# A change to a kernel

A Trainium2 kernel in raw Bass. Each change is traced through the code before it is run; then its result is given, and at the end why.

## The inputs

From the reference program:

~~~python
D_MODEL = 1024
BATCH = 1
SEQ = 512
DEPTH = 2
GRID_W = 64
CTX_LEN = 256
D_MIX = D_MODEL
N_GROUPS_MIX = 4
GROUP_W = D_MIX // N_GROUPS_MIX
D_FF = 4 * D_MODEL
NORM_EPS = 1e-6
GN_EPS = 1e-5
CONV_K = 31
CONV_NORM_GROUPS = 4
RW_HEAD = 64
RW_HEADS = GROUP_W // RW_HEAD
RW_DECAY_LORA = 64
RW_A_LORA = 64
RW_GATE_LORA = 128
RW_LNX_EPS = 64e-5
POOL_WINDOWS = (2, 4, 8, 16)
POOL_CH = GROUP_W // len(POOL_WINDOWS)
MLA_HEADS = 4
MLA_NOPE = 64
MLA_ROPE = 32
MLA_V = 64
MLA_Q_RANK = 256
MLA_KV_RANK = 128
ROPE_BASE = 10000.0
Q_BLOCK = 128
N_CONV_IN = 2 * GROUP_W
N_POOL_IN = GROUP_W
N_Q_IN = MLA_Q_RANK
N_RW_IN = 3 * GROUP_W + RW_GATE_LORA + 2 * RW_DECAY_LORA + 2 * RW_A_LORA
N_KV_IN = MLA_KV_RANK + MLA_ROPE
OFF_POOL = N_CONV_IN
OFF_Q = OFF_POOL + N_POOL_IN
OFF_RW = OFF_Q + N_Q_IN
OFF_KV = OFF_RW + N_RW_IN
P_IN = OFF_KV + N_KV_IN
RW_R = 0
RW_K = GROUP_W
RW_V = 2 * GROUP_W
RW_G = 3 * GROUP_W
RW_W = RW_G + RW_GATE_LORA
RW_A = RW_W + 2 * RW_DECAY_LORA
~~~

The reference program's inputs, by name, type and shape:

~~~text
x: float32 [1, 512, 1024]
c: float32 [1, 1024]
ctx: float32 [1, 256, 1024]
c_ctx: float32 [1024]
ada_w: float32 [2, 1024, 6144]
ada_b: float32 [2, 6144]
norm1_g: float32 [2, 1024]
norm2_g: float32 [2, 1024]
w_in: float32 [2, 1024, 2336]
w_out: float32 [2, 1024, 1024]
conv_dw: float32 [2, 31, 256]
conv_db: float32 [2, 256]
conv_gn_g: float32 [2, 256]
conv_gn_b: float32 [2, 256]
conv_pw: float32 [2, 256, 256]
pool_w: float32 [2, 4, 64, 64]
pool_scale: float32 [2, 256]
rw_mu_prev: float32 [2, 1152]
rw_mu_next: float32 [2, 1152]
rw_w0: float32 [2, 2, 256]
rw_w2: float32 [2, 2, 64, 256]
rw_a0: float32 [2, 2, 256]
rw_a2: float32 [2, 2, 64, 256]
rw_g2: float32 [2, 128, 256]
rw_kk: float32 [2, 256]
rw_ka: float32 [2, 256]
rw_rk: float32 [2, 4, 64]
rw_lnx_g: float32 [2, 256]
rw_lnx_b: float32 [2, 256]
mla_qn_g: float32 [2, 256]
mla_wuq: float32 [2, 256, 384]
mla_kvn_g: float32 [2, 128]
mla_wukv: float32 [2, 128, 512]
mlp_w1: float32 [2, 1024, 4096]
mlp_w2: float32 [2, 4096, 1024]
final_g: float32 [1024]
~~~

## The kernel

This version passes the check below. Parts that the changes do not touch are left out, as marked.

~~~python
from contextlib import ExitStack
import numpy as np
import concourse.bass as bass
from concourse import mybir
F32 = mybir.dt.float32
F32R = mybir.dt.float32r
U32 = mybir.dt.uint32
ALU = mybir.AluOpType
ACT = mybir.ActivationFunctionType
AX_X = mybir.AxisListType.X
P = 128
D = 1024
KT = D // P
CTX, LAT = 256, 512
TOK = CTX + LAT
# ... lines 16 to 18 left out
C = 64
# ... lines 20 to 23 left out
NOPE, ROPE = 64, 32
QD = NOPE + ROPE
# ... lines 26 to 31 stand in the diff
SPL = 2
NORM_EPS, GN_EPS, LNX_EPS = 1e-6, 1e-5, 64e-5
C1 = float(-0.5 * np.exp(-0.5))
SCALE = float(QD) ** -0.5
T = TOK * 4
OFF_POOL, OFF_Q, OFF_RW, OFF_KV = 512, 768, 1024, 2176
IN_UNITS = ([(("q", i), OFF_Q + P * i) for i in range(2)] + [(("kv", 0), OFF_KV), (("rope", 0), OFF_KV + P)]
# ... lines 39 to 44 left out
    at, n = {}, 0
    for name, width in names:
        at[name] = n
# ... lines 48 to 53 left out
VEC_L = columns(VEC)
# ... lines 55 to 63 left out
class Steps:
    def __init__(self):
        self.n = 0
    def up(self):
        self.n += 1
        return 1
class Signal:
    def __init__(self, sem, keys):
        self.sem, self.at = sem, {k: n + 1 for n, k in enumerate(keys)}
class Slots:
    def __init__(self, tensor, full, free):
        self.tensor, self.sem_full, self.sem_free, self.n, self.at = tensor, full, free, 0, {}
    def claim(self, key):
        self.at[key] = self.n
        self.n += 1
        return self.slot(key)
    def slot(self, key):
        return self.tensor[:, self.at[key] % 2, :]
    def reused(self, key):
        return self.at[key] >= 2
    def use(self, key):
        return self.at[key] // 2 + 1
    def full(self, key):
        return self.sem_full[self.at[key] % 2]
    def free(self, key):
        return self.sem_free[self.at[key] % 2]
# ... lines 90 to 104 left out
def rwkv_schedule():
    order = front(0) + [("v", 0)]
    for i in range(4):
        chain, other = scan(i), front(i + 1) if i < 3 else []
        for n, step in enumerate(other):
# ... lines 110 to 114 left out
        if i % 2:
            order.append(("post", i // 2))
        if i == 1:
            order.append(("v", 1))
# ... lines 119 to 125 stand in the diff
        base = (nc.sbuf_base + 31) // 32 * 32
        class Region:
            def __init__(self, offset):
                self.o = offset
            def __call__(self, name, shape, dt=F32):
                size = (int(np.prod(shape[1:])) * 4 + 31) // 32 * 32
                assert self.o + size <= nc.sbuf_usable_end, (name, self.o + size)
                t = nc.alloc_sbuf_tensor_at(name, shape, dt, offset=self.o)
                self.o += size
                return t
        R = Region(base)
        actH, actL, act_at = [], [], []
        for g in range(4):
            act_at.append(R.o)
            actH.append(R(f"act_hi{g}", [P, 2, TOK], F32R))
            actL.append(R(f"act_lo{g}", [P, 2, TOK], F32R))
        raw = R("raw_weights", [P, RAW, KT, P])
        whi = R("weights_hi", [P, SPL, KT, P], F32R)
        wlo = R("weights_lo", [P, SPL, KT, P], F32R)
# ... lines 145 to 151 stand in the diff
        stat = R("softmax_stats", [P, 4, HEADS * TOK // P])
        z_at = R.o
        zt = R("z_tiles", [P, 7, TOK])
        zv = R("z_v", [P, 2, TOK + 2 * C])
        free0 = R.o
# ... lines 157 to 168 stand in the diff
        q_sb = R("q_low_rank", [P, 2, TOK])
        ckv = R("kv_low_rank", [P, TOK])
        krope = R("k_rope", [P, TOK])
        ltmp = R("low_rank_tmp", [P, TOK])
        lrin = R("low_rank_rinv", [P, TOK])
        cs = R("cos_sin", [P, 2, LAT])
# ... lines 175 to 189 stand in the diff
        R = Region(act_at[2])
        acc = R("conv_normed", [P, 2, TOK])
        ptmp = R("pool_tmp", [P, PWID])
        R = Region(free0)
# ... lines 194 to 209 left out
        R = Region(stat_at)
        SP = R("rw_s_decayed", [P, C])
        PC = R("rw_p_end", [P, 2, NC])
        R = Region(act_at[1] + T)
# ... lines 214 to 219 left out
        psB = es.enter_context(nc.psum_tensor("psB", [P, 2, 1024], F32))
        A = Slots(psA, [sem("a0_full"), sem("a1_full")], [sem("a0_free"), sem("a1_free")])
        B = Slots(psB, [sem("b0_full"), sem("b1_full")], [sem("b0_free"), sem("b1_free")])
        V = lambda l, name, i=0, n=1: vec[:, l * VEC_L["end"] + VEC_L[name] + i:][:, 0:n]
        DR = lambda name, i=0, n=1: der[:, DER[name] + i:DER[name] + i + n]
        K = lambda name, n, i=0: cst[:, CST[name] + i:CST[name] + i + n]
        ident, ones, bones = K("ident", P), K("ones", P), K("bones", P)
# ... lines 227 to 229 left out
        PSC = 256
        first = lambda l: 0 if l == 0 else CTX
# ... lines 232 to 238 stand in the diff
        ada_after = lambda l, j: ADA_AFTER.get(j, 0) if l == 0 else 0
        for g in range(GROUPS):
            for j in range(UPG):
                units += [("split", "mlp")] + [("ada", 1)] * ada_after(0, j)
        units += [("split", u[0]) for u in IN_UNITS] + [("split", "out")] * 8
        mlp0[1] = len(units)
        units += [("split", "mlp")] * (UPG * GROUPS)
        split_no, unit_of_split, n = {}, [], 0
        for i, (kind, _) in enumerate(units):
# ... lines 248 to 250 left out
        ada_no = {i: k for k, i in enumerate(i for i, u in enumerate(units) if u[0] == "ada")}
# ... lines 252 to 254 left out
        c_in = sem("constants_in")
        mix_in = sem("mixing_constants_in")
        rw_in = sem("rwkv_constants_in")
        x_in = sem("x_loaded")
        x_kept = sem("x_kept")
        out_done = sem("out_stored")
# ... lines 261 to 266 stand in the diff
        norms = [(l, n) for l in ls for n in (1, 2)] + [(DEPTH, 0)]
        nk = [(n, k) for n in norms for k in range(KT)]
# ... lines 269 to 271 left out
        rms = Signal(sem("rms_ready"), norms)
        mod_ready = Signal(sem("modulated"), nk[:-KT])
        act_hi = Signal(sem("act_hi_ready"), nk[:-KT])
        act_lo = Signal(sem("act_lo_ready"), nk[:-KT])
# ... lines 276 to 331 left out
        def _(pe):
# ... lines 333 to 344 left out
            def linear(n, key, c0, hi=H, lo=L, plus=0, slots=0, each=None):
                dst = A.claim(key)
                if A.reused(key):
# ... lines 348 to 360 stand in the diff
                    if B.reused(("norm", key)):
                        pe.wait_ge(B.free(("norm", key)), B.use(("norm", key)) - 1)
                pe.wait_ge(sq_ready.sem, sq_ready.at[key, k])
                m = span(B.slot(("norm", key)), ones, sq[:, k % 2, :], k == 0, k == KT - 1, c0)
                m.then_inc(sq_used.sem if k < KT - 1 else B.full(("norm", key)), 1)
            def small(pool, key, c0, pairs, part=slice(0, P)):
                dst = pool.claim(key)
                if pool.reused(key):
                    pe.wait_ge(pool.free(key), pool.use(key) - 1)
                for i, (lhsT, rhs) in enumerate(pairs):
# ... lines 371 to 406 stand in the diff
                pe.wait_ge(lr_sq.sem, lr_sq.at[l, 2])
                small(B, (l, "kvstat"), 0, [(ones, kT[:, 0, :])])
# ... lines 409 to 635 left out
                pe.wait_ge(y_lo.sem, y_lo.at[l, 1])
# ... lines 637 to 676 stand in the diff
            cp = lambda o, i, **k: act.activation(o, i, ACT.Copy, **k)
            def split_hi(n, plus=0, i_plus=0):
                i = unit_of_split[n]
                act.wait_ge(w_in[i % RAW], 16 * (i // RAW + 1) + i_plus)
                act.activation(whi[:, n % SPL], raw[:, i % RAW], ACT.Copy).then_inc(w_hi, 1)
            def ahead(n, key, plus=0, i_plus=0, last=False):
                act.wait_ge(A.full(key), A.use(key) + plus)
# ... lines 684 to 691 left out
            def norm_root(key, c0):
                act.wait_ge(B.full(("norm", key)), B.use(("norm", key)))
                src = B.slot(("norm", key))
                act.activation(rinv[:, c0:], src[:, PSC + c0:], ACT.Sqrt, scale=1.0 / D, bias=NORM_EPS)\
                    .then_inc(rms.sem, 1)
            def operand_hi(key, c0):
                for k in range(KT):
# ... lines 699 to 707 stand in the diff
                for k in range(KT):
                    if l == 0:
                        act.wait_ge(x_in, 16)
                    else:
                        key = (0, "mlp", 0, 8 + k)
# ... lines 713 to 718 stand in the diff
                    act.wait_ge(x_kept, 16)
                nz = 0
                for name, i in (u[0] for u in IN_UNITS):
# ... lines 722 to 734 left out
                    elif name == "z":
                        if nz >= 2:
                            act.wait_ge(z_mixed.sem, z_mixed.at[l, z_order[nz - 2]])
                        cp(wa[:, nz % 2, :], src[:, PSC:])
                        act.activation(z_of(i), src[:, PSC:], ACT.Identity, scale=DR("c0", i)).then_inc(A.free(key), 1)
                        nz += 1
                    elif name == "cg":
                        act.activation(wb[:, i, c0:], src[:, PSC + c0:], ACT.Tanh, scale=0.5).then_inc(A.free(key), 1)
                    elif name == "pool":
# ... lines 744 to 747 left out
                        cp(pp[:, i, PL:PL + LAT], src[:, PSC + CTX:]).then_inc(A.free(key), 1)
# ... lines 749 to 754 left out
                act.activation(ltmp[:, :], src[:, PSC:], ACT.Sqrt, scale=1.0 / P, bias=NORM_EPS).then_inc(lr_rms.sem, 1)
# ... lines 756 to 766 left out
                def softmax(i):
                    e = PSC + (CTX if au[l][i][1] < CTX // P else TOK)
                    act.wait_ge(rowmax.sem, rowmax.at[l, i])
                    act.activation(wa[:, i % 2, 0:e - PSC], psA[:, A.at[(l, "s", i)] % 2, PSC:e], ACT.Exp,
                                           scale=SCALE, bias=stat[:, 1, i:i + 1], accum_out=stat[:, 2, i:i + 1])\
# ... lines 772 to 800 left out
                for i in range(2):
                    act.wait_ge(conv_pre.sem, conv_pre.at[l, i])
                    act.activation(q_sb[:, i, c0:], acc[:, i, c0:], ACT.Tanh).then_inc(conv_th.sem, 1)
# ... lines 804 to 814 left out
                act.activation(zt[:, 5, :], zt[:, 5, :], ACT.Tanh).then_inc(l_lora.sem, 1)
                act.activation(zt[:, 4, c0:], zt[:, 4, c0:], ACT.Tanh, scale=0.5).then_inc(g_th.sem, 1)
                for what, i, *rest in RW:
                    j, d, p = i // 2, i % 2, i % 2
                    un, n_ = (l, j, d), rest[0] if rest else 0
                    if what == "kk":
                        if j:
                            act.wait_ge(prep.sem, prep.at[l, 0, 1])
                        act.activation(nkk[:, :], zt[:, 2 + j, :], ACT.Square, scale=V(l, "kk", j)).then_inc(kk_sq.sem, 1)
# ... lines 824 to 841 left out
                    elif what == "prep" and n_ == 0:
                        act.wait_ge(cum.sem, cum.at[un])
                        act.activation(b[:, 2, :], b[:, 1, :], ACT.Exp, scale=C1).then_inc(exps.sem, 1)
                        act.activation(b3[:, p, :], b[:, 1, :], ACT.Exp, scale=-C1).then_inc(exps.sem, 1)
                    elif what == "prep" and n_ == 1:
                        act.wait_ge(dk.sem, dk.at[un])
                        act.activation(b[:, 0, :], b[:, 0, :], ACT.Exp, scale=C1).then_inc(exps.sem, 1)
# ... lines 849 to 854 left out
                    elif what == "t" and n_:
                        act.wait_ge(A.full((un, "t", n_)), A.use((un, "t", n_)))
                        cp(Tc[:, :, :], chunks(A.slot((un, "t", n_))[:, PSC:])).then_inc(A.free((un, "t", n_)), 1)
# ... lines 858 to 871 left out
                act.wait_ge(A.free((l, "out", KT - 1)), A.use((l, "out", KT - 1)))
# ... lines 873 to 878 stand in the diff
                        done = 8 * (l * GROUPS + g0) + j + 1
                        act.wait_ge(A.full(key), A.use(key) + 8 * g)
                        src = A.slot(key)
                        if j < 8:
                            if j >= 2:
                                act.wait_ge(A.free((l, "mlp", g0, j - 2)), A.use((l, "mlp", g0, j - 2)) + 8 * g)
# ... lines 885 to 907 left out
        def _(dve):
            step = Steps()
            tt, ts, stt = dve.tensor_tensor, dve.tensor_scalar, dve.scalar_tensor_tensor
            def derive(l):
# ... lines 912 to 914 left out
                ts(DR("nkk", 0, 2), V(l, "kk", 0, 2), -1.0, None, ALU.mult)
                ts(DR("s1", 0, 2), V(l, "ka", 0, 2), 0.5, None, ALU.mult)
                ts(DR("s2", 0, 2), V(l, "ka", 0, 2), -0.5, 1.0, ALU.mult, ALU.add)
                ts(DR("hg", 0, 2), V(l, "cgg", 0, 2), 0.5, None, ALU.mult)
# ... lines 919 to 940 stand in the diff
                    tt(tb[:, k % 2, c0:], x[:, k, c0:], rinv[:, c0:], ALU.mult).then_inc(vector_step, step.up())
                    dve.wait_ge(vector_step, step.n)
                    for s_, t0, tn in reversed(segs(c0)):
                        i = ts(hb[:, k % 2, t0:t0 + tn], tb[:, k % 2, t0:t0 + tn], DR(name, 2 * k + s_),
                               mods[:, l, 8 * shift + k, s_:s_ + 1], ALU.mult, ALU.add)
                    i.then_inc(mod_ready.sem, 1)
            def add_gated(l, src, m, gate, c0, key):
                for s_, t0, tn in reversed(segs(c0)):
                    i = stt(x[:, m, t0:t0 + tn], src[:, PSC + t0:PSC + t0 + tn], mods[:, l, 8 * gate + m, s_:s_ + 1],
                            x[:, m, t0:t0 + tn], ALU.mult, ALU.add)
                i.then_inc(A.free(key), 1)
# ... lines 952 to 975 stand in the diff
                        for o, s_, t in ((1, 0, CTX - 1), (CTX + 1, CTX, LAT - 1)):
                            k = stt(z[:, o:o + t], p[:, s_:s_ + t], V(l, "mup", i), z[:, o:o + t], ALU.mult, ALU.add)
                        k.then_inc(vector_step, step.up())
                        nz += 1
# ... lines 980 to 983 left out
                    elif name == "cg":
                        dve.wait_ge(A.free(key), A.use(key))
                        ts(wb[:, i, c0:], wb[:, i, c0:], 0.5, 0.5, ALU.mult, ALU.add).then_inc(vector_step, step.up())
                    elif name == "cv":
# ... lines 988 to 992 left out
                        if l == 0:
                            tt(u_sb[:, i, 15:15 + CTX], src[:, PSC:PSC + CTX], wb[:, i, 0:CTX], ALU.mult)
# ... lines 995 to 1001 stand in the diff
                for i in range(2):
                    q = stt(q_sb[:, i, c0:], q_sb[:, i, c0:], V(l, "qn", i), lrin[:, c0:], ALU.mult, ALU.mult)
                q.then_inc(lr_normed.sem, 1)
                dve.wait_ge(lr_rms.sem, lr_rms.at[l, 1])
                dve.reciprocal(ltmp[:, :], ltmp[:, :]).then_inc(B.free((l, "kvstat")), 1)
                dve.wait_ge(B.free((l, "kvstat")), B.use((l, "kvstat")))
                stt(ckv[:, :], ckv[:, :], V(l, "kvn"), ltmp[:, :], ALU.mult, ALU.mult).then_inc(lr_normed.sem, 1)
                dve.wait_ge(mix_in, 48 * (l + 1))
                def rotate(key, o, signal, skey):
# ... lines 1011 to 1015 left out
                    tt(rtmp[rp, :], src[rp, PSC + CTX:], cs[rp, 1, :], ALU.mult).then_inc(B.free(key), 1)
                    tt(o, o, cs[rp, 0, :], ALU.mult).then_inc(vector_step, step.up())
                    dve.wait_ge(vector_step, step.n)
                    dve.wait_ge(B.free(key), B.use(key))
                    tt(o, o, rtmp[rp, :], ALU.add).then_inc(signal.sem, 1)
# ... lines 1021 to 1026 left out
                def tap(count):
                    for _ in range(count):
# ... lines 1029 to 1043 left out
                        k.then_inc(vector_step, step.up())
# ... lines 1045 to 1048 left out
                def maxima(i):
# ... lines 1050 to 1052 left out
                    dve.tensor_reduce(stat[:, 0, i:i + 1], src[:, PSC:e], AX_X, ALU.max, negate=True)\
                        .then_inc(vector_step, step.up())
                    dve.wait_ge(vector_step, step.n)
                    ts(stat[:, 1, i:i + 1], stat[:, 0, i:i + 1], SCALE, None, ALU.mult).then_inc(rowmax.sem, 1)
                def mixed(i):
                    h, q = au[l][i]
                    dve.wait_ge(A.free((l, "s", i)), A.use((l, "s", i)))
                    dve.reciprocal(stat[:, 3, i:i + 1], stat[:, 2, i:i + 1]).then_inc(vector_step, step.up())
# ... lines 1061 to 1088 left out
                for i in range(2):
# ... lines 1090 to 1094 left out
                    ts(acc[:, i, CTX:], ctap[:, i, o:o + LAT], 1.0, None, ALU.mult).then_inc(conv_sum.sem, 1)
# ... lines 1096 to 1101 left out
                for i in range(2):
                    dve.wait_ge(conv_std.sem, conv_std.at[l, i])
                    dve.reciprocal(q_sb[:, i, c0:], q_sb[:, i, c0:]).then_inc(B.free((l, "cvar", i)), 1)
                    dve.wait_ge(B.free((l, "cvar", i)), B.use((l, "cvar", i)))
                    tt(acc[:, i, c0:], acc[:, i, c0:], q_sb[:, i, c0:], ALU.mult).then_inc(vector_step, step.up())
# ... lines 1107 to 1120 left out
                for what, i, *rest in RW:
# ... lines 1122 to 1126 left out
                    up = lambda i_: K("up" if d == 0 else "lo", C, i_ * C)
# ... lines 1128 to 1150 left out
                    elif what == "prep" and n_ == 2:
# ... lines 1152 to 1155 left out
                        tt(ba, ba, zt[:, 2 + j, :], ALU.mult).then_inc(vector_step, step.up())
# ... lines 1157 to 1200 left out
                    elif what == "t" and n_ == 0:
                        dve.wait_ge(A.free((un, "gram", 2)), A.use((un, "gram", 2)))
                        tt(XT[:, p], LT[:, :, :], m3(up(0)), ALU.mult).then_inc(vector_step, step.up())
                        dve.wait_ge(vector_step, step.n)
                        tt(XT[:, p], XT[:, p], m3(K("istack", C)), ALU.add).then_inc(xt_one.sem, 1)
                        dve.wait_ge(A.full((un, "t", 0)), A.use((un, "t", 0)))
                        src = chunks(A.slot((un, "t", 0))[:, PSC:])
                        tt(X[:, :, :], src, m3(lo(0)), ALU.mult).then_inc(A.free((un, "t", 0)), 1)
                        dve.wait_ge(A.free((un, "t", 0)), A.use((un, "t", 0)))
                        tt(X[:, :, :], X[:, :, :], m3(K("istack", C)), ALU.add).then_inc(x_one.sem, 1)
# ... lines 1211 to 1214 left out
                    elif what == "xt":
                        dve.wait_ge(A.full((un, "xt", n_)), A.use((un, "xt", n_)))
                        src = chunks(A.slot((un, "xt", n_))[:, PSC:])
                        masked_copy(XT[:, p], up(n_), src).then_inc(A.free((un, "xt", n_)), 1)
                    elif what == "w":
                        dve.wait_ge(scan_full.sem, scan_full.at[un, "w", n_])
                        ts(Wc[:, n_ % 2, :], scan_w, 1.0, None, ALU.mult).then_inc(scan_read.sem, 1)
# ... lines 1222 to 1234 left out
                    elif what == "s":
                        dve.wait_ge(y_full.sem, y_full.at[un])
                        src = psB[:, 0, PSC + c0:]
                        if d == 0:
                            if j:
                                dve.wait_ge(y_lo.sem, y_lo.at[l, 0])
                            ts(Y[:, c0:], src, 1.0, None, ALU.mult).then_inc(y_read.sem, 1)
                        else:
                            tt(Y[:, c0:], src, Y[:, c0:], ALU.add).then_inc(y_read.sem, 1)
                    elif what == "post":
# ... lines 1245 to 1256 left out
                        dve.reciprocal(b[:, 2, c0:], b[:, 2, c0:]).then_inc(A.free((l, i, "var")), 1)
                        dve.wait_ge(A.free((l, i, "var")), A.use((l, i, "var")))
                        tt(Y[:, c0:], Y[:, c0:], b[:, 2, c0:], ALU.mult).then_inc(vector_step, step.up())
                        dve.wait_ge(vector_step, step.n)
                        ts(Y[:, c0:], Y[:, c0:], V(l, "lg", i), V(l, "lb", i), ALU.mult, ALU.add)\
                            .then_inc(vector_step, step.up())
                        dve.wait_ge(vector_step, step.n)
                        tt(Y[:, c0:], Y[:, c0:], b3[:, 1, c0:], ALU.add).then_inc(vector_step, step.up())
# ... lines 1265 to 1267 left out
                        tt(Y[:, c0:], src[:, PSC + c0:], Y[:, c0:], ALU.mult).then_inc(A.free((l, i, "gate")), 1)
                dve.wait_ge(x_in, 16 * (l + 2))
                for m in range(KT):
                    key = (l, "out", m)
# ... lines 1272 to 1280 stand in the diff
                        done = 8 * (l * GROUPS + g0) + j + 1
                        if j < 8:
                            dve.wait_ge(relu_ready, done + 8 * g)
                            stt(hsq[:, j % 2, c0:], src[:, PSC + c0:], 0.0, relu[:, j % 2, c0:], ALU.max, ALU.mult)\
                                .then_inc(A.free(key), 1)
                            dve.wait_ge(hid_hi_ready, done + 8 * g)
                            tt(hid_lo[:, j, c0:], hsq[:, j % 2, c0:], f32(hid_hi[:, j, c0:]), ALU.subtract)\
                                .then_inc(hid_ready, 1)
                        else:
                            add_gated(l, src, j - 8, 5, c0, key)
# ... lines 1291 to 1305 stand in the diff
        @block.gpsimd
        def _(pool):
            step = Steps()
            def split_lo(n, plus=0, i_plus=0):
                i = unit_of_split[n]
                pool.wait_ge(w_hi, n + 1 + plus)
                pool.tensor_tensor(wlo[:, n % SPL], raw[:, i % RAW], f32(whi[:, n % SPL]), ALU.subtract)\
                    .then_inc(w_lo, 1)
            def operand_lo(key, c0):
                for k in range(KT):
                    pool.wait_ge(act_hi.sem, act_hi.at[key, k])
                    pool.tensor_tensor(L(k)[:, c0:], hb[:, k % 2, c0:], f32(H(k))[:, c0:], ALU.subtract)\
                        .then_inc(act_lo.sem, 1)
# ... lines 1319 to 1321 left out
            for l in ls:
                c0 = first(l)
                operand_lo((l, 1), 0)
                pool.wait_ge(act_lo.sem, act_lo.at[(l, 1), KT - 1])
# ... lines 1326 to 1330 left out
                for i in range(N_IN):
                    split_lo(n + SPL)
# ... lines 1333 to 1338 stand in the diff
                    cur, buf = pp[:, i, :], ps[:, i, :]
                    pool.tensor_tensor(buf[:, 1:PWID], cur[:, 0:PWID - 1], cur[:, 1:PWID], ALU.add)\
                        .then_inc(pool_step, step.up())
                    widths = ((2, 4), (8, 16))[i]
                    w, src, dst = 2, buf, ptmp[:, :]
                    for part, want in ((slice(0, 64), widths[0]), (slice(64, P), widths[1])):
                        while w < want:
                            h = w // 2
                            pool.wait_ge(pool_step, step.n)
                            pool.tensor_tensor(dst[:, w:PWID - w], src[:, w - h:PWID - w - h], src[:, w + h:PWID - w + h],
                                                    ALU.add).then_inc(pool_step, step.up())
                            src, dst, w = dst, src, 2 * w
                        pool.wait_ge(pool_step, step.n)
                        for s_, t0, tn in segs(c0):
                            o = PL if s_ == 0 else 8
                            pool.tensor_tensor(rcnt[part, i, t0:t0 + tn], src[part, o:o + tn], rcnt[part, i, t0:t0 + tn],
                                                    ALU.mult).then_inc(pool_step, step.up())
# ... lines 1356 to 1410 left out
        def _(sp):
            def load(i, plus_lo=0, plus_ada=0, at=None, plus=0):
                if i >= RAW:
                    before = i - RAW
                    if before in split_no:
                        sp.wait_ge(w_lo, split_no[before] + 1 + plus_lo)
                    else:
# ... lines 1418 to 1433 stand in the diff
                    sp.wait_ge(A.free((0, "mlp", 0, 15)), A.use((0, "mlp", 0, 15)) + 8 * (GROUPS - 1))
                    sp.wait_ge(A.free((0, "mlp", 0, 14)), A.use((0, "mlp", 0, 14)) + 8 * (GROUPS - 1))
                    sp.dma_start(kept, x[:, :, CTX:]).then_inc(x_kept, 16)
                sp.wait_ge(act_lo.sem, act_lo.at[(l, 1), KT - 1])
                if l == 1:
                    sp.wait_ge(x_kept, 16)
# ... lines 1440 to 1443 left out
                sp.dma_start(sw_a[:, :], small_a[l]).then_inc(mix_in, 16)
# ... lines 1445 to 1447 left out
                sp.wait_ge(A.free((l, "poolp", 1)), A.use((l, "poolp", 1)))
                sp.dma_start(reset[:, :], big[:, 0:TOK]).then_inc(rw_in, 16)
                sp.dma_start(sw_r[:, :], small_r[l]).then_inc(rw_in, 16)
                sp.wait_ge(y_lo.sem, y_lo.at[l, 1])
                if l == 0:
                    sp.dma_start(x[:, :, :], xT).then_inc(x_in, 16)
                else:
                    sp.dma_start(x[:, :, CTX:], kept).then_inc(x_in, 16)
# ... lines 1456 to 1463 left out
            for k in range(KT):
                sp.wait_ge(fin_ready.sem, fin_ready.at[(k,)])
                sp.dma_start(out[:, k, :], x[:, k, CTX:]).then_inc(out_done, 16)
            sp.wait_ge(out_done, 16 * KT)
def _tables():
# ... lines 1469 to 1474 left out
    for i in range(6):
        h = 1 << i
        lo = (r // (2 * h) == q // (2 * h)) & (r // h % 2 == 1) & (q // h % 2 == 0)
        up = (r // (2 * h) == q // (2 * h)) & (r // h % 2 == 0) & (q // h % 2 == 1)
# ... lines 1479 to 1497 left out
    for i, w in enumerate((2, 4, 8, 16)):
        for t0, n in ((0, CTX), (CTX, LAT)):
            s = np.arange(n)
            cnt = np.clip(s + w - w // 2, 0, n) - np.clip(s - w // 2, 0, n)
            g[64 * (i % 2):64 * (i % 2) + 64, BIG["rcnt"] + TOK * (i // 2) + t0:][:, :n] = 1.0 / cnt.astype(np.float32)
    return c, g
# ... lines 1504 to 1510 stand in the diff
            return tile(a["w_in"][l][:, c:c + P])
        w = np.zeros((D, P), a["w_in"].dtype)
        w[:, NOPE:QD] = a["w_in"][l][:, c:c + ROPE]
        return tile(w)
    def mlp(l, g, j):
# ... lines 1516 to 1527 stand in the diff
                units.append(mlp(l, g, j))
                for _ in range(ADA_AFTER.get(j, 0) if l == 0 else 0):
                    units.append(ada(1, t1))
                    t1 += 1
    stream = np.stack(units)
    vecs = []
    for l in range(DEPTH):
        for name in ("ada_b", "norm1_g", "norm2_g", "conv_dw", "conv_db", "conv_gn_g", "conv_gn_b", "pool_scale",
                     "rw_mu_prev", "rw_mu_next", "rw_w0", "rw_a0", "rw_kk", "rw_ka", "rw_rk", "rw_lnx_g", "rw_lnx_b",
                     "mla_qn_g", "mla_kvn_g"):
# ... lines 1538 to 1544 stand in the diff
        pw = np.zeros((P, 2, P), np.float32)
        for i in range(4):
# ... lines 1547 to 1554 left out
def kernel(**inputs):
    import concourse.bacc as _bacc
    from concourse.bass_utils import run_bass_kernel_spmd as _run
    nc = _bacc.Bacc("TRN2", target_bir_lowering=False, num_devices=1)
# ... lines 1559 to 1566 stand in the diff
~~~

## The check

Each version is built for the chip and then run in the instruction-level simulator with its race detector on. The run must end, and the outputs must be finite and agree with the reference within bounds. A version can fail by a data race, a semaphore race, a deadlock, NaN or inf, wrong values, a read of memory that it has not written, or a refusal by the build. The simulator fills memory that was never written with NaN and refuses most reads of bytes that still belong to an earlier tile. The race detector takes semaphore waits and drains, with what follows from them, as order. Queue order serves between TensorE's matmuls and transposes, except in the row-tile case below; on another engine it does not order a compute instruction's write after an earlier compute instruction's read, whatever the distance. It also counts as data races, when nothing orders them, two engines on one PSUM bank and 32-partition quadrant, reads included; two matmuls from different row tiles of one tiling mode into one bank and quadrant; and two Pool instructions in which different Q7 cores both read or both write the same 16 partitions, the cores being counted from each operand's start partition. A wait on an engine's compute instruction covers its earlier compute instructions. Most reads of SBUF or PSUM bytes last written under another tensor's name are refused, padding included.

## Change 1, to the kernel above

~~~diff
--- before.py
+++ after.py
@@ -26,6 +26,7 @@
 FF = 4 * D
 GROUPS = 4
 ADA_AFTER = {1: 2, **{j: 1 for j in range(2, 12)}}
+IN_ADA = [3, 3, 3, 3] + [1] * 9 + [2, 2, 1, 1, 2, 3]
 UPG = 16
 NT_MODS = 48
 RAW = 4
@@ -119,7 +120,7 @@
     return order
 def bc(ap, shape, axis):
     return ap.unsqueeze(axis).to_broadcast(shape)
-def trunk(nc, xT, stream, vecs, cond_in, consts, big, small_a, small_r, kept, out):
+def trunk(nc, xT, stream, vecs, cond_in, consts, big, small_a, small_r, kept, kept_rows, out):
     es = ExitStack()
     with es:
         sem = lambda name: es.enter_context(nc.semaphore(name))
@@ -145,7 +146,6 @@
         cst = R("consts_sb", [P, CST["end"]])
         vec = R("vecs_sb", [P, N_VEC])
         mods = R("mods", [P, DEPTH, NT_MODS, 2])
-        cond = R("cond", [P, KT, 2])
         der = R("derived", [P, DER["end"]])
         sw_r = R("small_r_sb", [P, SW_R["end"]])
         stat_at = R.o
@@ -157,12 +157,14 @@
         x = R("x_tiles", [P, KT, TOK])
         sq = R("squares", [P, 2, TOK])
         rinv = R("rinv", [P, TOK])
+        tb_at = R.o
         tb = R("normed", [P, 2, TOK])
         hb = R("modulated", [P, 2, TOK])
         hid_lo = R("hidden_lo", [P, 8, TOK], F32R)
         relu = R("relu", [P, 2, TOK])
         hsq = R("hidden_sq", [P, 2, TOK])
         hid_hi = Region(z_at)("hidden_hi", [P, 8, TOK], F32R)
+        rows2 = Region(tb_at)("silu_rows2", [P, 2, D])
         R = Region(free0)
         wa = R("work_a", [P, 2, TOK])
         wb = R("work_b", [P, 2, TOK])
@@ -175,15 +177,19 @@
         sw_a = R("small_a_sb", [P, SW_A["end"]])
         UL = 15 + CTX + 15
         u_sb = R("conv_u", [P, 2, UL + LAT + 15])
-        u_acc = R("conv_taps", [P, 2, CTX + 15 + LAT])
         PL = 8 + CTX + 16
         PWID = PL + LAT + 8
         pp = R("pool_p", [P, 2, PWID])
+        rows_at = R.o
+        u_acc = R("conv_taps", [P, 2, CTX + 15 + LAT])
         ps = R("pool_sums", [P, 2, PWID])
         rcnt = R("pool_rcnt", [P, 2, TOK])
         qT = R("q_t", [P, 2, TOK])
         kT = R("k_t", [P, 2, TOK])
         rtmp = R("rope_tmp", [P, LAT])
+        R = Region(rows_at)
+        rows = R("silu_rows", [P, 2, D])
+        rows_tmp = R("silu_rows_tmp", [P, 2, D])
         R = Region(act_at[1])
         v_tok = R("v_tok", [P, TOK // P, HEADS * HD])
         otok = R("o_tok", [P, TOK // P, HEADS * HD])
@@ -232,7 +238,7 @@
         segs = lambda c0: [(0, CTX, LAT)] + ([(1, 0, CTX)] if c0 == 0 else [])
         units = [("ada", 0)] * 16
         for i in range(N_IN):
-            units += [("split", IN_UNITS[i][0])] + [("ada", 0)] * (2 if i < 16 else 0)
+            units += [("split", IN_UNITS[i][0])] + [("ada", 0)] * IN_ADA[i]
         units += [("split", "out")] * 8
         mlp0 = {0: len(units)}
         LOOP = {0: 28, 1: 16}
@@ -261,6 +267,7 @@
         w_in = [sem(f"raw_full{i}") for i in range(RAW)]
         w_hi, w_lo, ada_used = sem("w_hi"), sem("w_lo"), sem("ada_used")
         cond_th, cond_ready = sem("cond_tanh"), sem("cond_ready")
+        rows_kept, rows_in = sem("silu_rows_kept"), sem("silu_rows_in")
         vector_step, pool_step = sem("vector_step"), sem("pool_step")
         relu_ready, hid_hi_ready, hid_ready = sem("relu_ready"), sem("hidden_hi_ready"), sem("hidden_ready")
         ls, hs = range(DEPTH), range(HEADS)
@@ -348,13 +355,6 @@
                     pe.wait_ge(A.free(key), A.use(key) - 1 + slots)
                 pe.wait_ge(w_lo, n + 1 + plus)
                 unit_products(dst, n % SPL, hi, lo, c0, each).then_inc(A.full(key), 1)
-            def modulation(i, dst, plus=0):
-                r = i % RAW
-                pe.wait_ge(w_in[r], 16 * (i // RAW + 1) + plus)
-                for k in range(KT):
-                    m = pe.matmul(dst, raw[:, r, k, :], cond[:, k, :],
-                                  start=k == 0, stop=k == KT - 1)
-                m.then_inc(ada_used, 1)
             def norm_sum(key, k, c0):
                 if k == 0:
                     dst = B.claim(("norm", key))
@@ -371,36 +371,19 @@
                     m = span(dst, lhsT, rhs, i == 0, i == len(pairs) - 1, c0, part)
                 m.then_inc(pool.full(key), 1)
             pe.wait_ge(c_in, 16 * 3)
-            pe.wait_ge(cond_ready, 1)
-            def ada_end(dst, key):
-                pe.matmul(dst[:, 512:514], ident, cond[:, 0, :], start=True, stop=True).then_inc(B.full(key), 1)
-            u = 0
             nsplit = 0
-            dst = B.claim(("ada", 0, 0))
-            if B.reused(("ada", 0, 0)):
-                pe.wait_ge(B.free(("ada", 0, 0)), B.use(("ada", 0, 0)) - 1)
-            for t in range(16):
-                modulation(u, dst[:, 2 * t:2 * t + 2])
-                u += 1
-            ada_end(dst, ("ada", 0, 0))
             for l in ls:
                 c0 = first(l)
+                if l:
+                    pe.wait_ge(ada_used, 2 * NT_MODS)
                 for k in range(KT):
                     norm_sum((l, 1), k, 0)
-                if l == 0:
-                    ada_dst = B.claim(("ada", 0, 1))
-                    if B.reused(("ada", 0, 1)):
-                        pe.wait_ge(B.free(("ada", 0, 1)), B.use(("ada", 0, 1)) - 1)
                 for i, (name, _) in enumerate(IN_UNITS):
                     normed = lambda k: pe.wait_ge(act_lo.sem, act_lo.at[(l, 1), k])
                     linear(nsplit, (l,) + name, c0 if name[0] in LAT_ONLY else 0, each=None if i else normed)
                     nsplit += 1
-                    u += 1
-                    for t in range(2 * i, 2 * i + 2) if l == 0 and i < 16 else ():
-                        modulation(u, ada_dst[:, 2 * t:2 * t + 2])
-                        u += 1
                 if l == 0:
-                    ada_end(ada_dst, ("ada", 0, 1))
+                    pe.wait_ge(ada_used, NT_MODS)
                 pe.wait_ge(mix_in, 48 * (l + 1))
                 pe.wait_ge(lr_sq.sem, lr_sq.at[l, 1])
                 small(B, (l, "qstat"), c0, [(ones, ltmp[:, :]), (ones, lrin[:, :])])
@@ -637,40 +620,29 @@
                 for m_ in range(KT):
                     linear(nsplit, (l, "out", m_), c0)
                     nsplit += 1
-                    u += 1
                     if m_:
                         norm_sum((l, 2), m_ - 1, c0)
                 norm_sum((l, 2), KT - 1, c0)
                 hh, hl = (lambda k: hid_hi[:, k, :]), (lambda k: hid_lo[:, k, :])
-                if l == 0:
-                    adst = B.claim((l, "ada1"))
-                    if B.reused((l, "ada1")):
-                        pe.wait_ge(B.free((l, "ada1")), B.use((l, "ada1")) - 1)
                 def group(g0, g, end=False):
                     normed = lambda k: pe.wait_ge(act_lo.sem, act_lo.at[(l, 2), k])
                     hidden = lambda k: pe.wait_ge(hid_ready, 8 * (l * GROUPS + g0) + k + 1 + 8 * g)
-                    n, i, t = nsplit + UPG * g0, mlp0[l] + LOOP[l] * g0, 0
+                    n = nsplit + UPG * g0
                     for j in range(UPG):
                         linear(n + j, (l, "mlp", g0, j), c0, *((H, L) if j < 8 else (hh, hl)), UPG * g, 8 * g,
                                {0: normed, 8: hidden}.get(j))
                         if end and j > 8:
                             norm_sum((DEPTH, 0), j - 9, CTX)
-                        i += 1
-                        for _ in range(ada_after(l, j)):
-                            modulation(i, adst[:, bass.ds(2 * t + 24 * g, 2)], 16 * (LOOP[l] // RAW) * g)
-                            i, t = i + 1, t + 1
                 if l == 0:
                     with pe.Fori(0, GROUPS) as g:
                         group(0, g)
                     A.n += UPG * (GROUPS - 1)
-                    ada_end(adst, (l, "ada1"))
                 else:
                     with pe.Fori(0, GROUPS - 1) as g:
                         group(0, g)
                     A.n += UPG * (GROUPS - 2)
                     group(GROUPS - 1, 0, True)
                 nsplit += UPG * GROUPS
-                u += LOOP[l] * GROUPS
             norm_sum((DEPTH, 0), KT - 1, CTX)
         @block.scalar
         def _(act):
@@ -699,9 +671,7 @@
                     act.wait_ge(mod_ready.sem, mod_ready.at[key, k])
                     cp(H(k)[:, c0:], hb[:, k % 2, c0:]).then_inc(act_hi.sem, 1)
             act.wait_ge(c_in, 48)
-            act.activation(mods[:, 1, 0:8, :], cond[:, :, :], ACT.Tanh, scale=0.5).then_inc(cond_th, 1)
-            split_hi(0)
-            split_hi(1)
+            act.activation(rows_tmp[:, :, :], rows[:, :, :], ACT.Tanh, scale=0.5).then_inc(cond_th, 1)
             n = 0
             for l in ls:
                 c0 = first(l)
@@ -713,6 +683,9 @@
                         act.wait_ge(A.free(key), A.use(key) + 8 * (GROUPS - 1))
                     square((l, 1), k, 0)
                 norm_root((l, 1), 0)
+                if l == 0:
+                    split_hi(0)
+                    split_hi(1)
                 operand_hi((l, 1), 0)
                 act.wait_ge(der_ready.sem, der_ready.at[(l,)])
                 if l == 1:
@@ -873,6 +846,11 @@
                 square((l, 2), KT - 1, c0)
                 norm_root((l, 2), c0)
                 operand_hi((l, 2), c0)
+                if l == 0:
+                    act.wait_ge(act_lo.sem, act_lo.at[(0, 2), KT - 1])
+                    act.wait_ge(rows_kept, 16)
+                    act.dma_start(rows2[:, :, :].rearrange("p s n -> p (s n)"), kept_rows.to_broadcast([P, 2 * D]))\
+                        .then_inc(rows_in, 16)
                 def group(g0, g, end):
                     for j in range(UPG):
                         key, nj = (l, "mlp", g0, j), n + UPG * g0 + j
@@ -919,22 +897,31 @@
                 ts(DR("hb", 0, 2), V(l, "cgb", 0, 2), 0.5, None, ALU.mult).then_inc(vector_step, step.up())
                 dve.wait_ge(vector_step, step.n)
                 ts(DR("c0", 0, 9), DR("c0", 0, 9), 1.0, None, ALU.add).then_inc(der_ready.sem, 1)
-            def modulations(l, key, t0, t1):
-                dve.wait_ge(B.full(key), B.use(key))
-                src = B.slot(key)[:, 0:2 * (t1 - t0)].rearrange("p (t s) -> p t s", s=2)
-                tt(mods[:, l, t0:t1, :], src, bc(V(l, "ada_b", t0, t1 - t0), [P, t1 - t0, 2], 2), ALU.add)\
-                    .then_inc(B.free(key), 1)
-                dve.wait_ge(B.free(key), B.use(key))
+            def modulate(l, i, silu, junk, t, plus=0, used=0):
+                unit = raw[:, i % RAW].rearrange("p k m -> p (k m)")
+                dve.wait_ge(w_in[i % RAW], 16 * (i // RAW + 1) + plus)
+                if ada_no[i]:
+                    dve.wait_ge(ada_used, ada_no[i] + used)
+                for s_ in range(2):
+                    feature = mods_flat[:, bass.ds(2 * NT_MODS * l + 2 * t + s_, 1)]
+                    k = stt(junk[:, s_, :], unit, 0.5, silu[:, s_, :], ALU.mult, ALU.mult, accum_out=feature)
+                k.then_inc(ada_used, 1)
+            def modulations(l, t0, t1, used):
+                dve.wait_ge(ada_used, used)
+                tt(mods[:, l, t0:t1, :], mods[:, l, t0:t1, :], bc(V(l, "ada_b", t0, t1 - t0), [P, t1 - t0, 2], 2), ALU.add)\
+                    .then_inc(vector_step, step.up())
+                dve.wait_ge(vector_step, step.n)
             def gains(l, name, scale, g):
                 o = DR(name, 0, 16).rearrange("p (t s) -> p t s", s=2)
                 stt(o, mods[:, l, 8 * scale:8 * scale + 8, :], 1.0, bc(V(l, g, 0, 8), [P, 8, 2], 2), ALU.add, ALU.mult)\
                     .then_inc(vector_step, step.up())
                 dve.wait_ge(vector_step, step.n)
-            def norm(key, c0, name, shift):
-                l = key[0]
+            def inverse(key, c0):
                 dve.wait_ge(rms.sem, rms.at[key])
                 dve.reciprocal(rinv[:, c0:], rinv[:, c0:]).then_inc(B.free(("norm", key)), 1)
                 dve.wait_ge(B.free(("norm", key)), B.use(("norm", key)))
+            def norm(key, c0, name, shift):
+                l = key[0]
                 for k in range(KT):
                     if k >= 2:
                         dve.wait_ge(act_lo.sem, act_lo.at[key, k - 2])
@@ -952,24 +939,33 @@
             def masked_copy(o, mask, src):
                 return dve.copy_predicated(o, mask.bitcast(U32).unsqueeze(1).to_broadcast(list(o.shape)), src)
             turned = []
+            mods_flat = mods[:, :, :, :].rearrange("p l t s -> p (l t s)")
             dve.wait_ge(c_in, 48)
             dve.wait_ge(cond_th, 1)
-            stt(mods[:, 1, 8:16, :], mods[:, 1, 0:8, :], 1.0, cond[:, :, :], ALU.add, ALU.mult)\
-                .then_inc(vector_step, step.up())
-            dve.wait_ge(vector_step, step.n)
-            ts(cond[:, :, :], mods[:, 1, 8:16, :], 0.5, None, ALU.mult).then_inc(cond_ready, 1)
+            stt(rows[:, :, :], rows_tmp[:, :, :], 1.0, rows[:, :, :], ALU.add, ALU.mult).then_inc(cond_ready, 1)
+            dve.wait_ge(cond_ready, 1)
             for l in ls:
                 c0 = first(l)
                 derive(l)
                 if l == 0:
-                    modulations(0, ("ada", 0, 0), 0, 16)
+                    for t in range(16):
+                        modulate(0, t, rows, rows_tmp, t)
+                        if t == 7:
+                            inverse((0, 1), 0)
+                    modulations(0, 0, 16, 16)
                 gains(l, "A1", 1, "n1")
+                if l:
+                    inverse((l, 1), 0)
                 norm((l, 1), 0, "A1", 0)
                 if l == 1:
                     dve.wait_ge(x_kept, 16)
-                nz = 0
-                for name, i in (u[0] for u in IN_UNITS):
+                nz, feature, at = 0, 16, 16
+                for n_, (name, i) in enumerate(u[0] for u in IN_UNITS):
                     key = (l, name, i)
+                    at += 1
+                    for _ in range(IN_ADA[n_] if l == 0 else 0):
+                        modulate(0, at, rows, psB, feature)
+                        at, feature = at + 1, feature + 1
                     if name == "z":
                         dve.wait_ge(A.free(key), A.use(key))
                         z, p = z_of(i), wa[:, nz % 2, :]
@@ -995,7 +991,7 @@
                         tt(u_sb[:, i, UL:UL + LAT], src[:, PSC + CTX:], wb[:, i, CTX:], ALU.mult)\
                             .then_inc(A.free(key), 1)
                 if l == 0:
-                    modulations(0, ("ada", 0, 1), 16, 48)
+                    modulations(0, 16, 48, 48)
                 dve.wait_ge(lr_rms.sem, lr_rms.at[l, 0])
                 dve.reciprocal(lrin[:, c0:], lrin[:, c0:]).then_inc(B.free((l, "qstat")), 1)
                 dve.wait_ge(B.free((l, "qstat")), B.use((l, "qstat")))
@@ -1272,9 +1268,17 @@
                     dve.wait_ge(A.full(key), A.use(key))
                     add_gated(l, A.slot(key), m, 2, c0, key)
                 gains(l, "A2", 4, "n2")
+                inverse((l, 2), c0)
                 norm((l, 2), c0, "A2", 3)
+                if l == 0:
+                    dve.wait_ge(rows_in, 16)
                 def group(g0, g):
+                    i, t = mlp0[l] + LOOP[l] * g0, 0
                     for j in range(UPG):
+                        i += 1
+                        for _ in range(ada_after(l, j)):
+                            modulate(1, i, rows2, psB, t + 12 * g, 16 * (LOOP[l] // RAW) * g, 12 * g)
+                            i, t = i + 1, t + 1
                         key = (l, "mlp", g0, j)
                         dve.wait_ge(A.full(key), A.use(key) + 8 * g)
                         src = A.slot(key)
@@ -1291,15 +1295,13 @@
                 if l == 0:
                     with dve.Fori(0, GROUPS) as g:
                         group(0, g)
-                    modulations(1, (0, "ada1"), 0, 48)
+                    modulations(1, 0, 48, 96)
                 else:
                     with dve.Fori(0, GROUPS - 1) as g:
                         group(0, g)
                     group(GROUPS - 1, 0)
             key = (DEPTH, 0)
-            dve.wait_ge(rms.sem, rms.at[key])
-            dve.reciprocal(rinv[:, CTX:], rinv[:, CTX:]).then_inc(B.free(("norm", key)), 1)
-            dve.wait_ge(B.free(("norm", key)), B.use(("norm", key)))
+            inverse(key, CTX)
             for k in range(KT):
                 stt(x[:, k, CTX:], x[:, k, CTX:], vec[:, V_FINAL + k:V_FINAL + k + 1], rinv[:, CTX:],
                                    ALU.mult, ALU.mult).then_inc(fin_ready.sem, 1)
@@ -1333,6 +1335,7 @@
                     n += 1
                 pool.wait_ge(pads.sem, pads.at[(l,)])
                 pool.wait_ge(mix_in, 48 * (l + 1))
+                pool.wait_ge(ada_used, NT_MODS)
                 for i in range(2):
                     pool.wait_ge(A.free((l, "pool", i)), A.use((l, "pool", i)))
                 for i in range(2):
@@ -1418,16 +1421,18 @@
                         sp.wait_ge(ada_used, ada_no[before] + 1 + plus_ada)
                 src = stream[i] if at is None else stream[bass.ds(at, 1)].rearrange("a p n -> (a p) n")
                 sp.dma_start(raw[:, i % RAW], src.rearrange("p (k m) -> p k m", k=KT)).then_inc(w_in[i % RAW], 16)
-            sp.dma_start(cond[:, :, :], cond_in).then_inc(c_in, 16)
+            sp.dma_start(rows[:, :, :].rearrange("p s n -> p (s n)"), cond_in.to_broadcast([P, 2 * D])).then_inc(c_in, 16)
             sp.dma_start(cst[:, :], consts).then_inc(c_in, 16)
             sp.dma_start(vec[:, :], vecs).then_inc(c_in, 16)
+            sp.dma_start(x[:, :, :], xT).then_inc(x_in, 16)
             for i in range(RAW):
                 load(i)
-            sp.dma_start(x[:, :, :], xT).then_inc(x_in, 16)
+            sp.wait_ge(cond_ready, 1)
+            sp.dma_start(kept_rows, rows[0:1, :, :].rearrange("p s n -> p (s n)")).then_inc(rows_kept, 16)
             n = RAW
             for l in ls:
                 first_in = 16 if l == 0 else mlp0[0] + LOOP[0] * GROUPS
-                while n < first_in + RAW:
+                while n < first_in + RAW + 1:
                     load(n)
                     n += 1
                 if l == 1:
@@ -1504,7 +1509,7 @@
 def _layout(a):
     cols = lambda v: np.asarray(v).reshape(-1, P).T
     tile = lambda w: w.reshape(KT, P, P).transpose(1, 0, 2).reshape(P, KT * P)
-    ada = lambda l, t: tile(a["ada_w"][l][:, P * t:P * (t + 1)])
+    ada = lambda l, t: a["ada_w"][l][:, P * t:P * (t + 1)].T
     def projection(l, i):
         (name, _), c = IN_UNITS[i]
         if name != "rope":
@@ -1516,12 +1521,13 @@
         if j < 8:
             return tile(a["mlp_w1"][l][:, D * g + P * j:][:, :P])
         return tile(a["mlp_w2"][l][D * g:D * (g + 1), P * (j - 8):P * (j - 7)])
-    units, t1 = [ada(0, t) for t in range(16)], 0
+    units, t0, t1 = [ada(0, t) for t in range(16)], 16, 0
     for l in range(DEPTH):
         for i in range(N_IN):
             units.append(projection(l, i))
-            if l == 0 and i < 16:
-                units += [ada(0, 16 + 2 * i), ada(0, 17 + 2 * i)]
+            for _ in range(IN_ADA[i] if l == 0 else 0):
+                units.append(ada(0, t0))
+                t0 += 1
         units += [tile(a["w_out"][l][:, P * m:P * (m + 1)]) for m in range(KT)]
         for g in range(GROUPS):
             for j in range(UPG):
@@ -1538,7 +1544,7 @@
             vecs.append(cols(a[name][l]))
     vecs.append(cols(a["final_g"]))
     vecs = np.concatenate(vecs, 1)
-    cond = np.stack([cols(a["c"][0]), cols(a["c_ctx"])], 2)
+    cond = np.concatenate([a["c"][0], a["c_ctx"]])[None]
     rows = lambda w: w.reshape(-1, P, w.shape[-1]).transpose(1, 0, 2).reshape(P, -1)
     sa, sr = [], []
     for l in range(DEPTH):
@@ -1559,8 +1565,9 @@
     arrays = {k: np.ascontiguousarray(v) for k, v in _layout({k: np.asarray(v) for k, v in inputs.items()}).items()}
     args = {k: nc.dram_tensor(k, v.shape, mybir.dt.from_np(v.dtype), kind="ExternalInput").ap() for k, v in arrays.items()}
     kept = nc.dram_tensor("kept", (P, KT, LAT), F32, kind="Internal").ap()
+    kept_rows = nc.dram_tensor("kept_rows", (1, 2 * D), F32, kind="Internal").ap()
     out = nc.dram_tensor("out_t", (P, KT, LAT), F32, kind="ExternalOutput").ap()
-    trunk(nc, kept=kept, out=out, **args)
+    trunk(nc, kept=kept, kept_rows=kept_rows, out=out, **args)
     r = _run(nc, [arrays], core_ids=[0])
     y = r.results[0]["out_t"]
     return y.transpose(2, 1, 0).reshape(1, LAT, D)
~~~

### Trace

**Step 1. Hunks in order.**
- `IN_ADA` has 19 counts. `trunk` gains `kept_rows`.
- `cond` leaves SBUF. `rows2` (8192 B) lies over `tb`/`hb`.
- `u_acc` moves behind `pp`. `rows` and `rows_tmp` (8192 B each) start at `rows_at`, over `u_acc`, `ps` and part of `rcnt`.
- `units` follow `IN_ADA`. New semaphores are `rows_kept` and `rows_in`.
- PE loses `modulation`, `ada_end` and three B claims. It gains waits on `ada_used` at 48 and 96.
- ACT takes the tanh on `rows`, delays `split_hi(0)` and `split_hi(1)`, and loads `rows2`.
- DVE gets `modulate`, `modulations` and `inverse`, with junk output in `rows_tmp` or `psB`.
- Pool gets a wait on `ada_used` at 48.
- SP broadcasts `cond_in` into `rows`, moves the `xT` load, stores `kept_rows`, and preloads one more unit.
- The host transposes the ada tiles, emits `IN_ADA` units and makes `cond` one row.

**Step 2. Unit counts.** `IN_ADA` sums to 12+9+11 = 32, so 16+32 = 48 features. Units run 0..15 ada, 16 split 0, 17..19 ada, 20 split 1, and so on to 66. `w_out` starts at 67 and `mlp0[0]` = 75. The host loop uses the same list. DVE's `at` begins at 16 and becomes 17 before the first modulate, which matches.

**Step 3. MLP group indices.** `i = mlp0[l]`, then `i += 1` per j. At j=1, i = base+2, the first ada after splits 0 and 1, and t is 0, 1. A group has 2+10 = 12 adas and 28 units. The middle trip g=2 waits `w_in` with plus 16*7*2 = 224 and `ada_used` with 24 added. The last trip ends at 96. The counts close.

**Step 4. Can the start deadlock?** Split 1 is now unit 20, in the same raw slot as unit 16. `load(20)` needs `w_lo` of split 0, and loads 16..19 need adas 12..15. DVE runs adas 0..7, then `inverse((0, 1), 0)`, then 8..15. The inverse needs `rms`, and ACT's `norm_root` now precedes both `split_hi` calls, so ACT does not block it. SP's bound `first_in + RAW + 1` = 21 includes unit 20 before SP waits on `act_lo`. No cycle appears in the printed lines; Pool's first two splits are in left-out lines.

**Step 5. In-phase progress.** An ada after split n_ needs the raw slot four units earlier, at worst split n_-2, whose conversion follows linear n_-4. DVE's work for that linear is already done. At n_=6, unit 37 needs unit 33, consumed at n_=4. In layer 1, the extra preload needs only the first input split, converted near the end of layer 0's MLP. No hang follows.

**Step 6. Arithmetic.** The row is (tanh(c/2)+1)c; the factor 0.5 in `modulate` completes SiLU. The host tile is `[128, 1024]`, one output feature per partition, contracted along the free axis. `c[0]` gives s=0 and `c_ctx` gives s=1. The features match `mods`' (l, t, s) order.

**Step 7. Does the junk race in PSUM?** `psB[:, s_, :]` is 4 KiB, two banks. In layer 0 it follows `inverse((0, 1), 0)`, which waited on ACT's `rms`, itself after PE's sum. PE's next B use follows `pe.wait_ge(ada_used, NT_MODS)`. In the MLP the junk follows `inverse((0, 2), 0)`, and PE's next sum follows `pe.wait_ge(ada_used, 2 * NT_MODS)`. Successive modulates wait on the previous `ada_used`. The Trainium skill's PSUM page forbids two engines on one bank and quadrant, reads included; these waits separate them.

**Step 8. Removed claims.** Two fewer B claims precede layer 0's mixing, so its parity is unchanged; layer 1 shifts by one. Fixed `psB[:, 0]` scan uses depend on left-out PE waits. The printed `y_lo` wait precedes norm (l,2), and the slot semaphores follow the claim numbers.

**Step 9. `rows2`.** It covers all of `tb` and 2048 B of `hb`. ACT waits for the last `act_lo` of (0,2), which covers readers of both. `rows_kept` at 16 covers the DRAM write, and DVE waits on `rows_in`. Layer 1's `tb` write follows `ada_used` 96. Closed.

**Step 10. `rows_tmp` against `rcnt`.** From `rows_at`: `u_acc` is 0..6272, `ps` 6272..12672, `rcnt` 12672..18816; `rows` is 0..8192, `rows_tmp` 8192..16384. The mixing loads follow SP's wait on the last `act_lo`, downstream of all sixteen junk writes. `x`, `rinv`, `tb` and `hb` end at 46080 from `free0`; `rows_at` is at least 47744. The startup data does not overlap them.

**Step 11. `rows` against `u_acc` and `ps`.** DVE's reads end at `ada_used` 48. DVE waits on it in `modulations(0, 16, 48, 48)` before tapping; Pool waits before writing `buf = ps`. Those engine reads are covered.

There is another reader: `sp.dma_start(kept_rows, rows[0:1, :, :]...).then_inc(rows_kept, 16)`. It reads partition 0, bytes 0..8192. Does anything wait for it before the overwrite? The only new wait is `act.wait_ge(rows_kept, 16)` behind `operand_hi((l, 2), c0)`, after mixing. `cond_ready` precedes the store's issue and `ada_used` counts DVE work. Neither includes its completion. Unchanged left-out lines cannot name the new semaphore.

**Step 12. Could later SP loads order it?** Adas from unit 4 on use loads issued behind the store, and DVE waits for them. The Trainium skill's DMA page says completion is not FIFO per issuing engine. It does promise that, on one SDMA engine and queue, an earlier descriptor has finished reading when a later one completes, so hardware exposure is small. The detector is stated to take only semaphore waits and drains as order. Pool's first `ps` write, starting at byte 6276, and DVE's `u_acc` write therefore have no accepted edge from the DMA read.

**Step 13. Forecast.** The unprotected read of `rows` partition 0 against the `ps`/`u_acc` writes is the first fault expected, a write-after-read data race. Numerics, counts and the PSUM handover close. The doubt is whether the detector credits same-queue DMA order.

Verdict before the run: it fails with a data race (chance of passing: 32 in 100).

### Result

The version passed the check.

## Why change 1 passed

A near version failed with a data race:

~~~text
RaceCondition: Single-core race (core 0)
WRITE(pool_sums_90) without proper synchronization with prior op READ(silu_rows_95) which is DVE instruction #175, but this WRITE is only synchronized with DVE instructions through #171.
[cut]
~~~

From that version to this one:

~~~diff
--- before.py
+++ after.py
@@ -1336,4 +1336,5 @@
                 pool.wait_ge(pads.sem, pads.at[(l,)])
                 pool.wait_ge(mix_in, 48 * (l + 1))
+                pool.wait_ge(ada_used, NT_MODS)
                 for i in range(2):
                     pool.wait_ge(A.free((l, "pool", i)), A.use((l, "pool", i)))
~~~

The easiest break is the reuse of `rows`. DVE reads it in every layer-0 `modulate`, and `ps` and `u_acc` overlay it. Pool's `pads`, `mix_in` and pool-input waits do not cover the last of those reads.

`pool.wait_ge(ada_used, NT_MODS)` does. DVE raises `ada_used` on the second `stt` of each feature, so 48 covers both reads of all 48 features before Pool writes `buf`, which is `ps`. The near version lacks only this line. Its message names Pool's `WRITE(pool_sums_90)` against `READ(silu_rows_95)` by DVE #175, with order only through #171; #175 is likely a late `modulate` read. DVE's own tap writes come after `modulations(0, 16, 48, 48)`.

The SP store to `kept_rows` also reads `rows`. Pool and DVE wait on `mix_in` at 48 before overwriting, and the printed `sw_a` load behind it is a later transfer from SP. The Trainium skill's DMA page says that, within one queue of one SDMA engine, a later descriptor's completion guarantees that earlier ones have finished reading. The run reported no race here; that the detector follows this same rule is likely, not shown.

The deciding rule comes from the check: a wait on an engine's compute instruction covers its earlier compute instructions.

On a chip. No chip run of this version is shown, and a pass in the simulator leaves that open.

The trace in hindsight. Step 12 went wrong. It recalled that an earlier descriptor "has finished reading when a later one completes", then concluded "no accepted edge from the DMA read". It assumed, unchecked, that the detector ignores what follows from a wait on a later DMA, although the check's text counts "what follows from them".

The printed code shows the chain: the store is issued on SP before `sp.dma_start(sw_a[:, :], small_a[l]).then_inc(mix_in, 16)`, and `pool.wait_ge(mix_in, 48 * (l + 1))` and DVE's same wait precede the writes. Only the read needs to be over, and the quoted rule covers reads. Step 11 overlooked this route; step 13 then ranked the read as a race. The passing version still has that store, and no race was reported.

Step 11 did name the Pool wait that closes the real risk. Step 5 also misstates its worst case. Unit 52, an ada after split 13, reuses the raw slot of unit 48, which is split 12, so the worst case is split n_-1 and not n_-2. By the step's own pattern that conversion follows linear n_-3, whose DVE work is also done, so its conclusion of no hang holds. The other counts recomputed (32 features, unit 37, the offsets 47744 and 18816) stand.

To carry over. When a change lets a new buffer share bytes with later ones, check for each engine that writes them a wait covering the last read by every reader. For a DMA reader, count a full wait on a later transfer of the same queue and SDMA engines as ending its read.
